# A change to a kernel

A Trainium2 kernel in Tile. Each change is traced through the code before it is run; then its result is given, and at the end why.

## The inputs

From the reference program:

~~~python
D_MODEL = 1024
BATCH = 1
SEQ = 2048
DEPTH = 1
EXPAND = 2
D_MIX = EXPAND * D_MODEL
D_CONV = D_MIX // 2
D_LRU = D_MIX - D_CONV
N_CONV_HEADS = 8
N_LRU_HEADS = 16
LRU_HEAD_DIM = D_LRU // N_LRU_HEADS
SHORT_CONV_WIDTH = 3
LRU_CONV_WIDTH = 4
RG_LRU_C = 8.0
RMS_EPS = 1e-6
IN_COLS = 4 * D_CONV + 2 * D_LRU
kernel_name = "hymba_shortconv_rglru_hybrid"
_drawn_inputs = setup_inputs
def setup_inputs(seed: int = 0) -> dict:
    key = jax.random.key(seed)
    ks = jax.random.split(key, 16)
    f32 = jnp.float32
    x = jax.random.normal(ks[0], (BATCH, SEQ, D_MODEL), f32)
    ln_g = 1.0 + 0.02 * jax.random.normal(ks[1], (D_MODEL,), f32)
    w_in = jax.random.normal(ks[2], (D_MODEL, IN_COLS), f32) * D_MODEL ** -0.5
    conv_w = jax.random.normal(ks[3], (SHORT_CONV_WIDTH, D_CONV), f32) * SHORT_CONV_WIDTH ** -0.5
    lru_conv_w = jax.random.normal(ks[4], (LRU_CONV_WIDTH, D_LRU), f32) * LRU_CONV_WIDTH ** -0.5
    lru_conv_b = 0.02 * jax.random.normal(ks[5], (D_LRU,), f32)
    w_a = jax.random.normal(ks[6], (N_LRU_HEADS, LRU_HEAD_DIM, LRU_HEAD_DIM), f32) * LRU_HEAD_DIM ** -0.5
    b_a = 0.02 * jax.random.normal(ks[7], (D_LRU,), f32)
    w_i = jax.random.normal(ks[8], (N_LRU_HEADS, LRU_HEAD_DIM, LRU_HEAD_DIM), f32) * LRU_HEAD_DIM ** -0.5
    b_i = 0.02 * jax.random.normal(ks[9], (D_LRU,), f32)
    a_init = jax.random.uniform(ks[10], (D_LRU,), f32, minval=0.9, maxval=0.999)
    lam = jnp.log(a_init) - jnp.log1p(-a_init)
    conv_out_g = 1.0 + 0.02 * jax.random.normal(ks[11], (D_CONV,), f32)
    lru_out_g = 1.0 + 0.02 * jax.random.normal(ks[12], (D_LRU,), f32)
    w_out = jax.random.normal(ks[13], (D_MIX, D_MODEL), f32) * D_MIX ** -0.5
    final_g = 1.0 + 0.02 * jax.random.normal(ks[14], (D_MODEL,), f32)
    return {"x": x, "ln_g": ln_g, "w_in": w_in, "conv_w": conv_w,
            "lru_conv_w": lru_conv_w, "lru_conv_b": lru_conv_b,
            "w_a": w_a, "b_a": b_a, "w_i": w_i, "b_i": b_i, "lam": lam,
            "conv_out_g": conv_out_g, "lru_out_g": lru_out_g,
            "w_out": w_out, "final_g": final_g}
def setup_inputs(seed=0):
    import zlib
    import numpy as np
    out = dict(_drawn_inputs(seed))
    spreads = {}
    factors = {'ln_g': 2.87,
     'b_a': 8.0,
     'b_i': 8.0,
     'conv_out_g': 32.34,
     'lru_out_g': 32.691,
     'final_g': 8.26,
     'lru_conv_b': 3.058}
    for name, (base, spread) in spreads.items():
        noise = np.random.default_rng([zlib.crc32(name.encode()), seed]).standard_normal(out[name].shape)
        drawn = base * np.exp(spread * noise) if base else spread * noise
        out[name] = __import__('jax').numpy.asarray(drawn.astype(out[name].dtype))
    for name, factor in factors.items():
        out[name] = (out[name] * factor).astype(out[name].dtype)
    return out
~~~

## The kernel

This version passes the check below. Parts that the changes do not touch are left out, as marked.

~~~python
from contextlib import ExitStack
import numpy as np
import concourse.bass as bass
import concourse.bacc as bacc
import concourse.tile as tile
from concourse import mybir
from concourse.bass_utils import run_bass_kernel_spmd
from concourse.masks import make_identity
from concourse._compat import with_exitstack
F32 = mybir.dt.float32
F32R = mybir.dt.float32r
AF = mybir.ActivationFunctionType
ALU = mybir.AluOpType
P = 128
D = 1024
S = 2048
C = 512
NC = S // C
NB = C // P
KT = D // P
# ... lines 21 to 28 left out
def hymba_kernel(ctx: ExitStack, tc: tile.TileContext, x, xt, w_in, par, lamc, w_gate, w_out, final_g, out):
    nc = tc.nc
    tp_ = ctx.enter_context(tc.tile_pool(name="tset", bufs=1))
    sp = ctx.enter_context(tc.tile_pool(name="sset", bufs=7))
    rawp = ctx.enter_context(tc.tile_pool(name="rawp", bufs=8))
    work = ctx.enter_context(tc.tile_pool(name="work", bufs=1))
# ... lines 35 to 37 left out
    pss = ctx.enter_context(tc.tile_pool(name="pss", bufs=2, space=bass.MemoryType.PSUM))
# ... lines 39 to 49 left out
        return work.tile([P, n], dt, tag=tag, bufs=bufs, name=name)
# ... lines 51 to 83 left out
    def make_klam():
        w = [small.tile([P, KT], F32, tag=f"kl{j}", name="kl") for j in range(4)]
        neg, s, s2, acc = w
        nc.vector.tensor_scalar(out=neg, in0=lam, scalar1=-1.0, scalar2=None, op0=ALU.mult)
# ... lines 88 to 90 left out
        return lambda: klam_rest(neg, s, s2, acc)
    def klam_rest(neg, s, s2, acc):
        nc.vector.tensor_scalar(out=acc, in0=s, scalar1=2.0, scalar2=None, op0=ALU.add)
        nc.vector.reciprocal(out=acc, in_=acc)
        nc.vector.tensor_tensor(out=s, in0=s, in1=acc, op=ALU.mult)
        nc.vector.tensor_tensor(out=s2, in0=s, in1=s, op=ALU.mult)
        nc.vector.tensor_scalar(out=acc, in0=s2, scalar1=1.0 / 15, scalar2=1.0 / 13,
                                op0=ALU.mult, op1=ALU.add)
        for k in (11, 9, 7, 5, 3):
            nc.vector.tensor_tensor(out=acc, in0=acc, in1=s2, op=ALU.mult)
            nc.vector.tensor_scalar(out=acc, in0=acc, scalar1=1.0 / k, scalar2=None, op0=ALU.add)
        nc.vector.tensor_tensor(out=acc, in0=acc, in1=s2, op=ALU.mult)
        nc.vector.tensor_tensor(out=acc, in0=acc, in1=s, op=ALU.mult)
        nc.vector.tensor_tensor(out=acc, in0=acc, in1=s, op=ALU.add)
        nc.vector.tensor_scalar(out=neg, in0=neg, scalar1=0.0, scalar2=None, op0=ALU.max)
        nc.vector.scalar_tensor_tensor(out=acc, in0=acc, scalar=2.0, in1=neg,
                                       op0=ALU.mult, op1=ALU.add)
        nc.vector.tensor_scalar(out=nklam, in0=acc, scalar1=4.0, scalar2=None, op0=ALU.mult)
        nc.vector.tensor_scalar(out=klam, in0=acc, scalar1=-8.0, scalar2=None, op0=ALU.mult)
    due = []
    work_on = [None]
    def at(slots, *fs):
        if slots == 0:
            for f in fs:
                f()
        else:
            due.append([slots, fs])
# ... lines 118 to 129 left out
    def low(v, hl, eng=None):
        tt(hl[1], v, hl[0].bitcast(F32), ALU.subtract, eng)
    held = [None]
    def defer(f):
        if held[0] is None:
            f()
        else:
            held[0].append(f)
    def release():
        fs, held[0] = held[0] or (), None
        for f in fs:
            f()
    def s_tile(dst, i):
        t = sp.tile([P, 2, C], F32R, tag="s", name="s")
        dst[i] = (t[:, 0, :], t[:, 1, :])
        return t
    def s_plan(n, r, dst):
        a11, a12, a21, a22 = r
        t, tiles = {}, {}
        def add(i):
            if i == 2:
                t[2] = aux("s1")
                tt(t[2], a21, a22, ALU.add)
            elif i == 1:
                t[1] = aux("s2")
                tt(t[1], t[2], a11, ALU.subtract)
            elif i == 3:
                tt(a21, a11, a21, ALU.subtract)
            else:
                tt(t[1], a12, t[1], ALU.subtract)
        def val(i):
            return {0: a11, 1: t.get(1), 2: t.get(2), 3: a21, 4: a12, 5: t.get(1), 6: a22}[i]
        def hi(i):
            tiles[i] = s_tile(dst, i)
            nc.scalar.copy(dst[i][0], val(i))
        def lo(i, eng=None):
# ... lines 166 to 172 stand in the diff
                lambda: (defer(lambda: hi(3)), lo(1)),
                lambda: (hi(2), lo(3), add(5)),
# ... lines 175 to 181 stand in the diff
    def s_loads(src, dst, order=ORDER, at_=ORDER):
        def one(i, q):
            tile_ = s_tile(dst, i)
            nc.sync.dma_start(tile_.bitcast(F32), src[q])
        return [lambda: None] + [lambda i=i, q=q: one(i, q) for i, q in zip(order, at_)]
    home = {i: i for i in range(7)}
    def t_tile(i, j):
        hi = tp_.tile([P, C], F32R, tag=f"th{home[i]}{j}", name="th")
        lo = tp_.tile([P, C], F32R, tag=f"tl{home[i]}{j}", name="tl")
        return hi, lo
    class TPrep:
        def __init__(self, j, r, dst):
            self.j, self.r, self.dst, self.t = j, r, dst, {}
        def val(self, i):
            b11, b12, b21, b22 = (self.r.get(n) for n in range(4))
            return {0: b11, 1: self.t.get(1), 2: self.t.get(2), 3: b12, 4: b21, 5: b22,
                    6: self.t.get(1)}[i]
        def hi(self, i, v=None):
            self.dst[i, self.j] = hl = t_tile(i, self.j)
            nc.scalar.copy(hl[0], self.val(i) if v is None else v)
        def lo(self, i, eng=None, v=None):
            low(self.val(i) if v is None else v, self.dst[i, self.j], eng)
    steps = [(kind, 0, k) for k in range(KT) for kind in "lab"]
    steps += [(kind, 1, k) for kind, k in zip("lablab", (0, 1, 1, 1, 0, 0))]
    steps += [(kind, 1, k) for k in range(2, KT) for kind in "lab"]
    steps += [("o", 0, m) for m in range(KT)]
    steps += [("o", 1, m) for m in (2, 3, 4, 5, 6, 7, 0, 1)]
    X_LATE = (0, 1)
    cols = {"l": (GLX, GLG), "a": (GC, GX), "b": (GB, GG)}
    def set_of(n):
        kind, h, _ = steps[n]
        return h + (2 if kind == "o" else 0)
    def opens(n):
        return n > 0 and set_of(n) != set_of(n - 1)
    def load_z(h, m, zr, wait):
        r = [piece("raw") for _ in range(4)]
        fs = []
        for i in range(2):
# ... lines 220 to 232 left out
            for q in range(2):
# ... lines 234 to 239 left out
                elif q == 1:
                    norms(z2, (1 - h) * KT, KT)
                zq = zq.rearrange("p (k t) -> p k t", k=NB)
                fs.append(lambda zz=zz, zq=zq: tt(zz, zz, zq, ALU.mult))
# ... lines 244 to 247 left out
    def load_s(n, d=2):
        kind, h, k = steps[n]
        if kind == "o":
            return load_z(h, k, True, d)[0]
        r = [piece("raw") for _ in range(4)]
        r[1], r[2] = r[2], r[1]
        for i in range(2):
            for q in range(2):
                nc.sync.dma_start(r[2 * i + q], w_in[cols[kind][i] + k, q])
        return r
# ... lines 258 to 274 left out
    def jobs():
        tjobs = [(t, j) for t in (2, 3) for j in range(NB)]
        for ph, m in ((0, 0), (0, 1), (1, 2), (1, 3)):
# ... lines 278 to 301 left out
            def more():
                if b:
# ... lines 304 to 307 left out
                    at(1, lambda: [nc.sync.dma_start(to[n], v) for n, v in enumerate((b22, b11, b12, b21))])
# ... lines 309 to 316 left out
            else:
                items = [(n, v, nothing) for n, v in enumerate((a12, a22, a11, a21))]
            for n, (i, v, after) in enumerate(items):
# ... lines 320 to 325 left out
                nc.scalar.copy(t[:, 0:C], v)
# ... lines 327 to 346 left out
    class Change:
# ... lines 348 to 356 left out
        def cut(self, todo):
            for i, j in todo:
                if (i, j) not in self.dst:
                    self.dst[i, j] = t_tile(i, j)
                nc.scalar.copy(self.dst[i, j][0], self.r[i, j])
            for i, j in todo:
                low(self.r[i, j], self.dst[i, j])
# ... lines 364 to 402 left out
        def of_w(self, q):
# ... lines 404 to 410 left out
            if q in (6, 7, 9, 15):
                self.place((3, 1, 2, 6)[(6, 7, 9, 15).index(q)])
# ... lines 413 to 415 left out
        def place(self, i):
            for j in range(NB):
                th, tl = self.dst[i, j] = t_tile(i, j)
                self.r[i, j] = tl.bitcast(F32)
                nc.sync.dma_start(self.r[i, j], td[self.t, j][(1, 2, 3, 6).index(i)])
# ... lines 421 to 426 left out
    def norm_rows(b):
# ... lines 428 to 430 left out
        nc.scalar.activation(out=junk, in_=x0[b], func=AF.Square, accum_out=ss)
        nc.scalar.activation(out=rs, in_=ss, func=AF.Sqrt, scale=1.0 / D, bias=eps)
        nc.vector.reciprocal(out=rs, in_=rs)
        nc.vector.tensor_scalar(out=x0[b], in0=x0[b], scalar1=rs, scalar2=0.0, op0=ALU.mult, op1=ALU.add)
# ... lines 435 to 438 left out
        for _ in range(n):
            nc.tensor.transpose(spun[0][:, 0:P], ident, ident)
    def turn(c, kt, dst, act):
        pool, tag = ((pss, "s"), (psu, "u"))[act]
        tp = pool.tile([P, C], F32, tag=tag, name="tp")
        for b in range(NB):
            nc.tensor.transpose(tp[:, b * P:(b + 1) * P], x0[c * NB + b][:, kt * P:(kt + 1) * P], ident)
        g = pt[:, LN_G + kt:LN_G + kt + 1]
        if act:
            nc.scalar.activation(out=dst, in_=tp, func=AF.Copy, scale=g)
        else:
            nc.vector.tensor_scalar(out=dst, in0=tp, scalar1=g, scalar2=None, op0=ALU.mult)
    def second_half():
        rs, rst = [small.tile([P, R], F32, tag=f"rs{n}", name="rs4") for n in range(2)]
        nc.vector.memset(rs, 1.0)
        def rows(c, b, ss):
            t = wt("hl", "xrow", bufs=HL)
            r0 = ((2 + c) * NB + b) * P
            nc.sync.dma_start(t, x[r0:r0 + P, :])
            at(3, lambda: nc.scalar.activation(out=t, in_=t, func=AF.Square, accum_out=ss[:, b:b + 1]))
        def root(c, ss):
            def store():
                for q in range(P // R):
                    nc.sync.dma_start(rsx[c][:, q * R:(q + 1) * R], rst[q * R:q * R + NB, :])
            nc.scalar.activation(out=rs[:, 0:NB], in_=ss, func=AF.Sqrt, scale=1.0 / D, bias=eps)
            at(1, lambda: nc.vector.reciprocal(out=rs[:, 0:NB], in_=rs[:, 0:NB]))
            at(1, lambda: nc.vector.transpose(rst, rs))
            at(3, store)
        def cols(c, kt):
            t2 = wt("hl", "xcol", bufs=HL)
            rb, t = t2[:, 0:C], t2[:, C:2 * C]
            nc.sync.dma_start(rb.rearrange("p (b q) -> p b q", b=NB),
                              rsx[c].rearrange("(o b) p -> o b p", o=1).broadcast_to((P, NB, P)))
            nc.sync.dma_start(t, xt[kt * P:(kt + 1) * P, (2 + c) * C:(3 + c) * C])
            at(3, lambda: nc.vector.scalar_tensor_tensor(
# ... lines 474 to 480 stand in the diff
                at(free.pop(0) - 7, lambda c=c, b=b: rows(c, b, ss[c]))
            at(free[0] - 6, lambda c=c: root(c, ss[c]))
        for c in range(2):
            for kt in range(KT):
                at(free.pop(1) - 7, lambda c=c, kt=kt: cols(c, kt))
    normed = [False, False]
    sums, summed = [None], [0]
    def head_norms(h):
        sm_ = sums[0]
        rt, = hl_tile("rt")
        rh, rl = rt[:, 0:C], rt[:, C:2 * C]
        d = 2 if h else 0
        at(6 + d, lambda: hl_done(1))
        v = {}
        def split():
            nc.scalar.copy(rh, sm_)
            tt(rl, sm_, rh.bitcast(F32), ALU.subtract)
        def add():
            v["ps"] = pss.tile([P, C], F32, tag="s", name="norm_ps")[:NR, 0:KT * R]
            parts = [(n, q) for n in range(2) for q in (rh, rl)]
            for m, (n, q) in enumerate(parts):
                nc.tensor.matmul(v["ps"], sel[n], q[:, (1 - n) * KT * R:(2 - n) * KT * R],
                                 start=m == 0, stop=m == 3)
        def root():
            v["rs"] = aux("hn")[:NR, 0:KT * R]
            nc.vector.transpose(v["rs"], v["ps"])
            nc.scalar.activation(out=v["rs"], in_=v["rs"], func=AF.Sqrt, scale=inv_hd, bias=eps[:NR])
        def store():
            for w in range(3):
                k0 = (w + 1) % 3 * KT
                for q in range(4):
                    p0 = w * R + q * 8
                    nc.sync.dma_start(
                        rsd[h].rearrange("i b k t -> (i b) k t")[:, k0:k0 + KT, q * R:(q + 1) * R],
                        v["rs"][p0:p0 + 8].rearrange("p (k r) -> p k r", k=KT))
# ... lines 516 to 531 left out
    def finish(d0, h, kt, y, sil, gain, to=None):
        z = sil if to is None else to
        def f1():
            nc.vector.scalar_tensor_tensor(out=z, in0=y, scalar=gain, in1=sil,
                                           op0=ALU.mult, op1=ALU.mult)
# ... lines 537 to 542 left out
        at(d0 + 2, lambda: nc.scalar.activation(out=y, in_=y, func=AF.Square))
        at(d0 + 3, lambda: head_sums(h, kt, y))
    def silu(g, late=0, eng=None):
# ... lines 546 to 550 left out
        at(4 + late, lambda: tt(g, g, sg[0], ALU.mult, eng or nc.gpsimd))
    def load_gate_w(k):
# ... lines 553 to 556 left out
        def part():
            nc.gpsimd.tensor_scalar(out=bh, in0=bd, scalar1=1.0, scalar2=0.0, op0=ALU.mult, op1=ALU.add)
            nc.gpsimd.tensor_tensor(out=bl, in0=bd, in1=bh.bitcast(F32), op=ALU.subtract)
        at(3, part)
# ... lines 561 to 563 left out
    def lru(h, k, late=0, early=0):
        o1 = wt("o1", "xl", n=N2 + 4)
# ... lines 566 to 568 left out
        else:
            nc.scalar.copy(o1[:, 0:4], hx[:, k, :])
# ... lines 571 to 576 left out
        def cj(j):
            nc.vector.scalar_tensor_tensor(out=v["u"], in0=o1[:, 1 + j:1 + j + N2], scalar=lw[j],
                                           in1=v["u"], op0=ALU.mult, op1=ALU.add)
        def keep():
            if h == 0:
                nc.scalar.copy(hx[:, k, :], o1[:, N2:N2 + 4])
        def sth():
            v["st"] = st = hl_tile("st", 2)
            at(6, lambda: hl_done(2))
            for j, hi in enumerate((LO, HI)):
                nc.scalar.copy(st[j][hi], v["u"][hi])
        def stl():
            st = v["st"]
            for i in range(2):
                sl = slice(i * C, (i + 1) * C)
                for j, (hi, lo) in enumerate(((LO, HI), (HI, LO))):
                    tt(st[j][lo, sl], v["u"][hi, sl], st[j][hi, sl].bitcast(F32), ALU.subtract)
        def gates(i):
# ... lines 595 to 598 left out
            for j in range(2):
                ps.append(pss.tile([P, C], F32, tag="s", name="gate"))
# ... lines 601 to 603 left out
        def sigs(i):
            sl = slice(i * C, (i + 1) * C)
            for j, (hi, lo) in enumerate(((LO, HI), (HI, LO))):
                for g_, src, bias in ((v["r"], hi, BA), (v["i"], lo, BI)):
                    nc.scalar.activation(out=g_[hi, sl], in_=v["ps"][j][src], func=AF.Sigmoid,
                                         bias=pt[src, bias + k:bias + k + 1])
        def s0():
            tt(v["u"], v["i"], v["u"], ALU.mult)
        def s1():
            v["T"] = wt("ig", "T", bufs=IG)
            nc.scalar.activation(out=v["T"], in_=v["r"], func=AF.Tanh, scale=nklam[:, k:k + 1])
        def s1b():
            nc.scalar.activation(out=v["r"], in_=v["r"], func=AF.Exp, scale=klam[:, k:k + 1])
        def s2():
            nc.scalar.activation(out=v["T"], in_=v["T"], func=AF.Sqrt)
        def s3():
            nc.vector.scalar_tensor_tensor(out=v["u"], in0=v["r"], scalar=1.0, in1=v["u"],
                                           op0=ALU.add, op1=ALU.mult)
        def s4():
            tt(v["u"], v["T"], v["u"], ALU.mult)
        def s5():
            r = v["r"]
            init = 0.0 if h == 0 else hl[:, k:k + 1]
            nc.vector.tensor_tensor_scan(out=r, data0=r, data1=v["u"], initial=init,
                                         op0=ALU.mult, op1=ALU.add)
# ... lines 629 to 634 left out
        def put(which, bank, other):
            dst = {11: o1[:, 4:4 + C], 12: o1[:, 4 + C:4 + N2], 21: g[:, 0:C], 22: g[:, C:N2]}[which]
            combine(dst, bank, other)
            if other is RAW:
                return
            if which == 12:
                at(1, c0)
                at(2, lambda: cj(1), lambda: cj(2), keep, gw)
                at(3, lambda: cj(3))
                for slots, *fs in ((5 - early, sth), (6 - early, stl), (8, lambda: gates(0)), (8, lambda: sigs(0)),
                                   (10, lambda: gates(1)), (11 - h - early, lambda: sigs(1)), (12, s1, s0),
                                   (13, s1b), (14, s2, s3), (15, s4), (16, s5), (17, out_)):
                    at(slots + late, *fs)
            if which == 21:
                silu(g, late, nc.vector if late or not h else None)
        return put
    RAW = "raw"
    def combine(dst, bank, other):
        if other is None or other is RAW:
            nc.scalar.copy(dst, bank)
        elif other is rsb.get(0):
            tt(dst, dst if bank is None else bank, other, ALU.mult)
# ... lines 657 to 660 left out
    def conv_a(h, k):
# ... lines 662 to 665 left out
        else:
            at(4, lambda: nc.scalar.copy(p[:, 2:4], hp[:, k, :]))
# ... lines 668 to 671 left out
        def mj(j):
            nc.vector.scalar_tensor_tensor(out=tcur["t"], in0=p[:, 2 + j:2 + j + N2], scalar=cw[j],
                                           in1=tcur["t"], op0=ALU.mult, op1=ALU.add)
        def keep():
            if h == 0:
                nc.scalar.copy(hp[:, k, :], p[:, 2 + N2:4 + N2])
        def put(which, bank, other):
            if which in (11, 12):
                combine(p[:, 4:4 + C] if which == 11 else p[:, 4 + C:4 + N2], bank, other)
            else:
                if which not in xx:
                    xx[which] = aux("xx")
                combine(xx[which], bank, other)
                if other is RAW:
                    return
            if which == 12:
                at(1, lambda: tt(p[:, 4 + C:4 + N2], p[:, 4 + C:4 + N2], xx[22], ALU.mult))
            if which == 21:
                tt(p[:, 4:4 + C], p[:, 4:4 + C], xx[21], ALU.mult)
                at(1, lambda: defer(m1))
                at(2, lambda: mj(1), lambda: mj(2), keep)
        return put
    def conv_b(h, k):
        g = wt("o2", "gb", bufs=O2)
        def put(which, bank, other):
            t = tcur["t"]
            if which == 11 and other is None:
                tt(t[:, 0:C], bank, t[:, 0:C], ALU.mult)
            elif which == 11:
                tt(other, bank, other, ALU.add)
                tt(t[:, 0:C], other, t[:, 0:C], ALU.mult)
            elif which == 12 and other is None:
                tt(t[:, C:N2], bank, t[:, C:N2], ALU.mult)
            elif which == 12:
                tt(other, bank, other, ALU.add)
                tt(t[:, C:N2], other, t[:, C:N2], ALU.mult)
            else:
                combine(g[:, 0:C] if which == 21 else g[:, C:N2], bank, other)
            if which == 21:
                silu(g, 0, None if h else nc.vector)
                finish(5 if h and k == KT - 1 else 6, h, k, t, g, pt[:, CG + k:CG + k + 1])
        return put
    fg = [None]
    sm_u2, sm_q1 = [None], [None]
    def outp(ph, m):
# ... lines 717 to 730 left out
        def rows(first, i):
            load(i)
            first.append(row(i))
        last = ph == 1 and m == 1
        if ph == 1 and m in X_LATE:
# ... lines 736 to 739 left out
            at(3 if last else 4, lambda: (add[0](), add.append(row(order[1]))))
            at(5 if last else 7, lambda: add[1]())
        elif ph == 1 or m not in X_LATE:
# ... lines 743 to 745 left out
        def fin(i):
# ... lines 747 to 756 left out
            def f1():
                nc.scalar.activation(out=xr[i], in_=ob[i], func=AF.Square, accum_out=rs)
                nc.scalar.activation(out=rs, in_=rs, func=AF.Sqrt, scale=1.0 / D, bias=eps)
            def f2():
                nc.vector.reciprocal(out=rs, in_=rs)
                nc.vector.scalar_tensor_tensor(out=ob[i], in0=ob[i], scalar=rs, in1=fg[0],
                                               op0=ALU.mult, op1=ALU.mult)
# ... lines 764 to 769 left out
        def put(which, bank, other):
            i, d = which // 10 - 1, which % 10 - 1
            combine(ob[i][:, d * C:(d + 1) * C], bank, other)
            if which == 12:
                fin(0)
            if which == 21:
                fin(1)
        half = [slice(d * C, (d + 1) * C) for d in range(2)]
        sq = [small.tile([P, 4], F32, tag="sq", bufs=2, name="sq") for _ in range(2)] if last else None
        def square(i, d, n):
            nc.scalar.activation(out=xr[i][:, half[d]], in_=ob[i][:, half[d]], func=AF.Square,
                                 accum_out=sq[i][:, n:n + 1])
        def bias(i):
            nc.vector.tensor_scalar(out=sq[i][:, 1:2], in0=sq[i][:, 0:1], scalar1=1.0 / D, scalar2=EPS,
                                    op0=ALU.mult, op1=ALU.add)
# ... lines 785 to 791 left out
        def scaled(i, d):
            nc.vector.scalar_tensor_tensor(out=ob[i][:, half[d]], in0=ob[i][:, half[d]], scalar=sq[i][:, 3:4],
                                           in1=fg[0][:, half[d]], op0=ALU.mult, op1=ALU.mult)
            store(i, d, nc.sync)
        def put_last(which, bank, other):
# ... lines 797 to 801 left out
                tt(xr[1][:, half[0]], xr[1][:, half[0]], sm_u2[0], ALU.add)
                tt(xr[0][:, half[0]], xr[0][:, half[0]], sm_q1[0], ALU.add)
            elif which == 11:
                square(0, 0, 0)
                bias(1)
                tt(ob[1][:, half[1]], ob[1][:, half[1]], fg[0][:, half[1]], ALU.mult)
            elif which == 12:
                square(0, 1, 2)
                bias(0)
                root(0)
                scaled(0, 0)
            else:
                square(1, 0, 2)
                scaled(0, 1)
                root(1)
                scaled(1, 0)
                nc.scalar.activation(out=ob[1][:, half[1]], in_=ob[1][:, half[1]], func=AF.Copy,
                                     scale=sq[1][:, 3:4])
                store(1, 1, nc.scalar)
        return put_last if last else put
    def mm(bank, S_, T_, i, j, start, stop, more=False, k=None):
        sh, sl = S_[i]
        th, tl = T_[i if k is None else k, j]
        js = slice(j * P, (j + 1) * P)
        for n, (a, b) in enumerate(((sh, th), (sh, tl), (sl, th))):
            nc.tensor.matmul(bank, a[:, js], b, start=start and n == 0, stop=stop and n == 2,
                             skip_group_check=more)
    def bank(s=False):
        if s:
            return pss.tile([P, C], F32, tag="s", name="bank")
        return psu.tile([P, C], F32, tag="u", name="bank")
    def sm(tag):
        return small.tile([P, C], F32, tag=tag, name=tag)
    N = len(steps)
    T = {}
# ... lines 837 to 842 stand in the diff
            kind, h, k = steps[n]
# ... lines 844 to 850 stand in the diff
                order = dict(order=BLOCKS, at_=range(4) if kind == "o" else BLOCKS)
            elif opens(n - 1):
                order = dict(order=AFTER, at_=AFTER)
            plan[n] = s_loads(src, Sn[n], **order) if src is not None else s_plan(n, load_s(n, d), Sn[n])
    def prep(n, s):
        if n < N:
            plan[n][s]()
    ENG = mybir.EngineType
    g = nc.gpsimd
    with tc.manual_schedule(engines={ENG.PE, ENG.Activation, ENG.DVE, ENG.Pool, ENG.SP}):
        spin(34)
        klam_late = make_klam()
        Wr = [[piece("raw") for _ in range(4)] for _ in range(2)]
        tr = [{} for _ in range(NB)]
        raw0 = [wt("hl", "traw", bufs=HL) for _ in range(NB)]
        for j in range(NB):
            for i in range(2):
                tr[j][2 * i] = raw0[j][:, i * C:(i + 1) * C]
        def get_w(m, i):
            half, q = divmod(i, 2)
            nc.sync.dma_start(Wr[m][i], w_in[cols[steps[m][0]][half] + steps[m][2], q])
        def get_x(kt):
            nc.sync.dma_start(tr[kt % NB][kt // NB * 2], xt[kt * P:(kt + 1) * P, 0:C])
        for f, *v in ((get_w, 0, 0), (get_x, 0), (get_w, 0, 2), (get_x, 1), (get_x, 2), (get_x, 3),
                      (get_w, 0, 1), (get_x, 4), (get_w, 0, 3), (get_x, 5), (get_x, 6), (get_x, 7),
                      (get_w, 1, 0), (get_w, 1, 2), (get_w, 1, 1), (get_w, 1, 3)):
            f(*v)
        for b in range(NB, 2 * NB):
            nc.sync.dma_start(x0[b], x[b * P:(b + 1) * P, :])
        xh = [[tp_.tile([P, C], F32, tag=f"{t}2{b}", name="xh") for t in ("th", "tl")] for b in range(NB)]
        for b in range(NB):
            for n in range(2):
                nc.sync.dma_start(xh[b][n], x[b * P:(b + 1) * P, n * C:(n + 1) * C])
        Sp = [{} for _ in range(PLAIN)]
        Tp = [TPrep(j, tr[j], T) for j in range(NB)]
        S0 = {}
        def s_hi(m, i, eng=None):
            if m == 1 and i == 3:
                Sp[m][i] = t_tile(1, 3)
            else:
                t = s_tile(Sp[m], i)
                if m == 0:
                    S0[i] = t
            if eng is None:
                nc.scalar.copy(Sp[m][i][0], Wr[m][i])
            else:
                eng.tensor_scalar(out=Sp[m][i][0], in0=Wr[m][i], scalar1=1.0, scalar2=None, op0=ALU.mult)
        def s_lo(m, i, eng=None):
            low(Wr[m][i], Sp[m][i], eng)
        def gain(kt):
            return pt[:, LN_G + kt:LN_G + kt + 1]
        def raw_hi(kt, eng=None):
            i, j = kt // NB * 4, kt % NB
            T[i, j] = t_tile(i, j)
            if eng is None:
                nc.scalar.activation(out=T[i, j][0], in_=tr[j][i // 2], func=AF.Copy, scale=gain(kt))
            else:
                eng.tensor_scalar(out=T[i, j][0], in0=tr[j][i // 2], scalar1=gain(kt), scalar2=None, op0=ALU.mult)
        def raw_lo(kt):
            i, j = kt // NB * 4, kt % NB
            nc.vector.scalar_tensor_tensor(out=T[i, j][1], in0=tr[j][i // 2], scalar=gain(kt),
                                           in1=T[i, j][0].bitcast(F32), op0=ALU.mult, op1=ALU.subtract)
        s_hi(0, 0, nc.vector)
        raw_hi(0, nc.vector)
        s_lo(0, 0)
        s_hi(0, 2)
        raw_lo(0)
        s_lo(0, 2)
        for kt in range(1, NB):
            raw_hi(kt)
            raw_lo(kt)
        s_hi(0, 1)
        s_lo(0, 1)
# ... lines 924 to 936 stand in the diff
            t = T[ts[part], j]
            order = ((a, 0, 0), (b, 0, 0), (a, 1, 0), (b, 1, 0), (a, 0, 1), (b, 0, 1)) if spread else (
                (a, 0, 0), (a, 0, 1), (a, 1, 0), (b, 0, 0), (b, 0, 1), (b, 1, 0))
            for n, ((bk, s), w, v) in enumerate(order):
                first = part == 0 and j == 0 and (n < 2 if spread else n % 3 == 0)
                last = part == 1 and j == NB - 1 and n % 3 == 2
                nc.tensor.matmul(bk, s[w][:, j * P:(j + 1) * P], t[v], start=first, stop=last,
                                 skip_group_check=True)
        raw = [[bank(), bank()] for _ in range(2)]
        for part in range(2):
            for j in range(NB):
                products(0, raw[0], part, j, (0, 4), j == 0)
        for b in range(NB, 2 * NB):
            norm_rows(b)
        lru0 = lru(0, 0)
        lru0(11, raw[0][0], RAW)
        lru0(21, raw[0][1], RAW)
        def second(j):
            for n, tag in ((1, "tl6"), (3, "th6")):
                tr[j][n] = tp_.tile([P, C], F32, tag=f"{tag}{j}", name="traw")
            for i in range(2):
                turn(1, j + i * NB, tr[j][2 * i + 1], i)
            B12 = T[3, j] = t_tile(3, j)
# ... lines 960 to 980 stand in the diff
        conv0 = conv_a(0, 0)
        conv0(21, raw[1][1], RAW)
        def roots():
            ps = pss.tile([P, C], F32, tag="s", name="rsb")
            for b in range(NB):
                nc.tensor.transpose(ps[:, b * P:(b + 1) * P], rs0[:, b:b + 1].broadcast_to((P, P)), ident)
            rsb[0] = sm("rr")
            nc.scalar.copy(rsb[0], ps)
        def scaled(j):
            for i in (0, 4):
                v = tr[j][i // 2]
# ... lines 992 to 1012 stand in the diff
        lru0(22, c22, None)
        lru0(12, c12, None)
        second_half()
        bits = []
        def bit(j):
            b11, b12, b21, b22 = (tr[j][n] for n in range(4))
            def copy(i, v):
                T[i, j] = t_tile(i, j)
                nc.scalar.copy(T[i, j][0], v)
            return [lambda: tt(b11, b12, b11, ALU.subtract),
                    lambda: (copy(2, b11), tt(b12, b22, b12, ALU.subtract)),
                    lambda: (tt(b22, b22, b11, ALU.subtract), low(b11, T[2, j])),
                    lambda: (copy(1, b22), last(j), low(b22, T[1, j]))]
        t6 = {}
        def last(j):
            t6[j] = aux("t6") if j == 3 else sm(("q1", "u2", "rr")[j])
            tt(t6[j], tr[j][2], tr[j][3], ALU.subtract)
        for j in range(NB):
            bits += bit(j)
        def do_bits(n):
            for f in bits[:n]:
                f()
            del bits[:n]
        def plain(m, order, after):
            cc = {}
            for s, which in enumerate(order):
                cc[which] = bank()
                aa, (ku, kl) = (0, 2)[which // 10 - 1], ((0, 4), (3, 5))[which % 10 - 1]
                for part in range(2):
                    tick()
                    after(2 * s + part)
                    for j in range(NB):
                        mm(cc[which], Sp[m], T, aa + part, j, part == 0 and j == 0,
                           part == 1 and j == NB - 1, k=(ku, kl)[part])
                yield which, cc[which]
        def after1(s):
            s_hi(2, (2, 3, 0, 1)[s])
            do_bits(2)
            s_lo(2, (2, 3, 0, 1)[s])
            if s == 2:
                conv0(11, raw[1][0], rsb[0])
                conv0(22, kept[22], None)
        kept = {}
        for which, b in plain(1, (22, 12), after1):
# ... lines 1057 to 1078 stand in the diff
            S_ = Sn[n]
            last = n + 1 == N
            new = not last and set_of(n + 1) != set_of(n)
            soon = n + 2 < N and set_of(n + 2) != set_of(n + 1)
            put = lru(h, k, 2) if opens(n) and kind == "l" else consumer[kind](h, k)
            if n == 3 * KT + 6:
                work_on[0] = jobs()
            if opens(n):
                cc = {}
                for s, (which, i, t) in enumerate(((12, 1, 5), (22, 3, 5), (11, 1, 4), (21, 3, 4),
                                                   (11, 0, 0), (12, 0, 7), (22, 2, 7), (21, 2, 0))):
                    tick()
                    change.slot(8 + s)
                    if s in (0, 3, 4, 6):
                        prep(n + 1, (3, 4, 5, 6)[(0, 3, 4, 6).index(s)])
                    first = which not in cc
                    if first:
                        cc[which] = bank()
                    for j in range(NB):
                        mm(cc[which], S_, T, i, j, first and j == 0, not first and j == NB - 1, k=t)
                    if not first:
                        put(which, cc[which], None)
                    if s == 4:
                        load_next(n + 2, 4)
                continue
            late = opens(n - 1)
            bk = {}
            slots = (0, 6) + ORDER[1:] if not late else AFTER
            if kind != "o" and n > 1 and opens(n - 2):
                slots = (0, 3, 1, 6, 2, 4, 5)
            for s in range(6 if late else 8 if new or last else 7):
                i = slots[s]
                place[0] = {"l": 0, "a": 7, "b": 14}.get(kind, 0) + s
                if i == 2 and slots[3] == 6:
                    held[0] = []
                tick()
# ... lines 1115 to 1121 left out
                if late:
                    if i != 1 or kind != "o":
                        change.slot(16 + s)
                    if s == 0:
                        prep(n, 7)
                elif n > 0 and opens(n - 2):
                    if s == 0:
                        prep(n, 5)
                        prep(n, 6)
                    elif s == 2:
                        prep(n, 7)
                elif s == 0:
                    held[0] = []
                    prep(n, 6)
                elif s == 2:
                    prep(n, 7)
                if new and s > 0:
                    if s in (1, 3, 4, 5):
                        prep(n + 1, (1, 3, 4, 5).index(s) + 1)
                    elif s > 5:
                        prep(n + 2, s - 5)
                elif s > 0:
                    if i == 2 and not late and held[0] is None or i == 1 and late:
                        held[0] = []
                    if i != 2 or kind != "o" or not late:
                        prep(n + 1, s - 1)
                if s == 3:
                    load_next(n + 2, 3 if late else 4)
                if i == 6 and not late and s < 4:
                    if pend is not None:
# ... lines 1152 to 1155 left out
                        for j in range(NB):
                            mm(B, S6, T, 6, j, alone and j == 0, j == NB - 1, not alone)
# ... lines 1158 to 1164 left out
                for j in range(NB):
                    mm(bk[b], S_, T, i, j, first and j == 0, j == NB - 1, not first)
                if i == 0:
                    q1 = sm_q1[0] = sm("q1")
                    nc.scalar.copy(q1, bk["A"])
                    release()
                elif i == 1:
                    u2 = sm_u2[0] = sm(("u2", "rr")[n % 2])
                    nc.scalar.copy(u2, bk["A"])
                    release()
                    if late and kind == "o":
                        change.slot(16 + s)
                elif i == 2:
                    rr = sm(("rr", "u2")[n % 2])
                    nc.scalar.copy(rr, bk["A"])
                    release()
                    put(22, bk["B"], rr)
                    if late:
                        put(12, bk["D"], rr)
                        if kind == "o":
                            prep(n + 1, s - 1)
                elif i == 4:
                    put(11, bk["C"], q1)
                elif i == 5 and not late:
                    put(12, bk["A"], None)
                elif i == 6:
                    put(21, bk["B"], u2)
            if new:
                T = T2
            elif not last:
                pend = (S_, bk["B"], put, u2)
# ... lines 1196 to 1201 left out
def kernel(**inputs):
# ... lines 1203 to 1212 left out
    host = {
        "x": a["x"].reshape(S, D),
        "xt": a["x"].reshape(S, D).T,
# ... lines 1216 to 1225 left out
    for name, v in host.items():
        v = np.ascontiguousarray(v)
        arrays[f"in_{name}_dram"] = v
        args.append(nc.dram_tensor(f"in_{name}_dram", v.shape, mybir.dt.from_np(v.dtype),
                                   kind="ExternalInput").ap())
    args.append(nc.dram_tensor("out_0_dram", (S, D), F32, kind="ExternalOutput").ap())
# ... lines 1232 to 1235 left out
~~~

## The check

Each version is built for the chip and then run in the instruction-level simulator with its race detector on. The run must end, and the outputs must be finite and agree with the reference within bounds. A version can fail by a data race, a semaphore race, a deadlock, NaN or inf, wrong values, a read of memory that it has not written, or a refusal by the build. The simulator fills memory that was never written with NaN and refuses most reads of bytes that still belong to an earlier tile. Tile gives a tile its slot at its first write; tiles of one tag take their slots in the order in which the code first writes them, while other ready work may be reordered; a deadlock over slots is found when the kernel is built.

## Change 1, to the kernel above

~~~diff
--- before.py
+++ after.py
@@ -166,7 +166,7 @@
             low(val(i), dst[i], eng)
             if PLAIN <= n < 3 * KT:
                 at(3 if eng else 2, lambda: nc.sync.dma_start(sd[n][i], tiles[i].bitcast(F32)))
-        g = nc.gpsimd if PLAIN < n < 3 * KT else None
+        g = nc.gpsimd if PLAIN + 6 < n < 3 * KT else None
         return [lambda: (add(2), add(1)),
                 lambda: (hi(0), lo(0, g), add(3)),
                 lambda: defer(lambda: hi(1)),
@@ -175,7 +175,7 @@
                 lambda: (hi(4), lo(4, g), lo(2)),
                 lambda: defer(lambda: hi(5)),
                 lambda: (hi(6), lo(6, g), lo(5))]
-    PLAIN = 3
+    PLAIN = 4
     ORDER = (0, 1, 3, 2, 4, 5, 6)
     AFTER = (0, 4, 5, 1, 3, 2, 6)
     BLOCKS = (1, 3, 0, 2)
@@ -474,7 +474,7 @@
                 out=t, in0=t, scalar=pt[:, LN_G + kt:LN_G + kt + 1], in1=rb,
                 op0=ALU.mult, op1=ALU.mult))
             at(5, lambda: nc.sync.dma_start(xnd[c][kt], t))
-        free = [21 * k + s - 2 for k in range(KT) for s in (2, 15, 17, 20) if 21 * k + s > 20]
+        free = [21 * k + s + 2 for k in range(KT) for s in (2, 15, 17, 20) if 21 * k + s > 20]
         ss = [small.tile([P, NB], F32, tag="ss4", bufs=2, name="ss4") for _ in range(2)]
         for c in range(2):
             for b in range(NB):
@@ -837,6 +837,8 @@
     Sn = {}
     plan = {}
     consumer = {"l": lru, "a": conv_a, "b": conv_b, "o": outp}
+    redone = [n for n, (kind, h, k) in enumerate(steps) if h == 1 and kind != "o" and
+              0 < 3 * k + "lab".index(kind) < PLAIN]
     def load_next(n, d=2):
         if n < N:
             Sn[n] = {}
@@ -844,7 +846,7 @@
             src = None
             if kind == "o":
                 src = so[h, k] if (h, k) in made else None
-            elif h == 1 and (k > 0 or kind == "l"):
+            elif h == 1 and n not in redone:
                 src = sd[3 * k + "lab".index(kind)]
             order = {}
             if opens(n):
@@ -924,13 +926,13 @@
         raw_hi(4)
         raw_lo(4)
         s_hi(0, 3)
-        s_lo(0, 3, g)
+        s_lo(0, 3)
         for kt in range(NB + 1, 2 * NB):
             raw_hi(kt)
             raw_lo(kt)
         for i in (0, 2, 1, 3):
             s_hi(1, i)
-            s_lo(1, i, g if i > 1 else None)
+            s_lo(1, i)
         klam_late()
         def products(m, cc, part, j, ts, spread=False):
             a, b = ((cc[n], Sp[m][2 * n + part]) for n in range(2))
@@ -960,21 +962,17 @@
             nc.scalar.copy(B12[0], tr[j][1])
             Tp[j].hi(5)
             low(tr[j][1], B12)
-            Tp[j].lo(5, g)
+            Tp[j].lo(5)
         for part in range(2):
             for j in range(NB):
-                if part == 1 and j == 2:
-                    second(0)
+                if part == 1 and j > 1:
+                    second(j - 2)
                 products(1, raw[1], part, j, (0, 4))
         rs0, rest = [small.tile([P, NB], F32, tag="ss4", bufs=2, name="ss0") for _ in range(2)]
         for b in range(NB):
             for n in range(2):
                 v, acc = xh[b][n], (rs0, rest)[n][:, b:b + 1]
-                if n:
-                    nc.vector.scalar_tensor_tensor(out=v, in0=v, scalar=1.0, in1=v, op0=ALU.mult, op1=ALU.mult,
-                                                   accum_out=acc)
-                else:
-                    nc.scalar.activation(out=v, in_=v, func=AF.Square, accum_out=acc)
+                nc.scalar.activation(out=v, in_=v, func=AF.Square, accum_out=acc)
         tt(rs0, rs0, rest, ALU.add)
         nc.scalar.activation(out=rs0, in_=rs0, func=AF.Sqrt, scale=1.0 / D, bias=eps)
         nc.vector.reciprocal(out=rs0, in_=rs0)
@@ -992,21 +990,29 @@
                 nc.vector.scalar_tensor_tensor(out=v, in0=v, scalar=gain(j + i), in1=rsb[0],
                                                op0=ALU.mult, op1=ALU.mult)
                 Tp[j].hi(i)
-                Tp[j].lo(i, g)
+        def scaled_lo(j):
+            for i in (0, 4):
+                Tp[j].lo(i)
         Wr.append(load_s(2))
         for i in range(4):
             nc.sync.dma_start(sd[0][i], S0[i].bitcast(F32))
         c12, c22 = bank(), bank()
         for j in range(NB):
-            if j + 1 < NB:
-                second(j + 1)
+            if j + 2 < NB:
+                second(j + 2)
             if j == 2:
                 roots()
                 lru0(11, None, rsb[0])
                 lru0(21, None, rsb[0])
-            if j >= 2:
-                scaled(2 * j - 4)
-                scaled(2 * j - 3)
+                scaled(0)
+                scaled(1)
+            if j == 3:
+                scaled_lo(0)
+                scaled(2)
+                scaled_lo(1)
+                scaled(3)
+                scaled_lo(2)
+                scaled_lo(3)
             for cc, n in ((c12, 0), (c22, 2)):
                 mm(cc, Sp[0], T, n, j, j == 0, False, k=3)
                 mm(cc, Sp[0], T, n + 1, j, False, j == NB - 1, k=5)
@@ -1057,22 +1063,40 @@
             kept[which] = b
         conv0(12, kept[12], None)
         conv0(21, None, rsb[0])
-        load_next(3)
+        Wr.append(load_s(3))
         def after2(s):
-            do_bits(2)
-            if s in (1, 2, 3, 4, 6, 7):
-                prep(3, (0, 1, 2, 3, 0, 4, 5)[s - 1])
-            if s >= 4:
-                j = s - 4
-                for i, v in ((3, tr[j][1]), (6, t6[j])):
-                    T[i, j] = t_tile(i, j)
-                    nc.scalar.copy(T[i, j][0], v)
-                for i, v in ((3, tr[j][1]), (6, t6[j])):
-                    low(v, T[i, j])
+            if s % 2 == 0:
+                s_hi(3, (2, 3, 0, 1)[s // 2])
+            do_bits(1)
+            if s % 2 == 0:
+                s_lo(3, (2, 3, 0, 1)[s // 2])
+            if s > 5:
+                for j in (2 * s - 12, 2 * s - 11):
+                    T[6, j] = t_tile(6, j)
+                    nc.scalar.copy(T[6, j][0], t6[j])
+                    low(t6[j], T[6, j])
         put = conv_b(0, 0)
         for which, b in plain(2, (22, 12, 11, 21), after2):
             put(which, b, None)
         load_next(4)
+        def after3(s):
+            if s in (1, 2, 3, 4, 6, 7):
+                prep(4, (0, 1, 2, 3, 0, 4, 5)[s - 1])
+            if s >= 6:
+                js = (2 * s - 12, 2 * s - 11)
+                for j in js:
+                    T[3, j] = t_tile(3, j)
+                    nc.scalar.copy(T[3, j][0], tr[j][1])
+                for j in js:
+                    low(tr[j][1], T[3, j])
+        put = lru(0, 1)
+        for which, b in plain(3, (11, 12, 22, 21), after3):
+            if which == 12:
+                kept[0] = b
+            else:
+                put(which, b, None)
+        put(12, kept[0], None)
+        load_next(5)
         pend = None
         for n in range(PLAIN, N):
             kind, h, k = steps[n]
~~~

### Trace

1. The hunks in order.
 - `s_plan`: `g` becomes gpsimd only for `10 < n < 24`. `PLAIN` goes from 3 to 4, which touches `Sp`, the `sd` stores and the loop start.
 - `second_half`: `free` slots move by +4.
 - `redone` is new and selects which h=1 steps are rebuilt instead of loaded from `sd`.
 - Prologue: `s_lo(0, 3)` and `s_lo(1, i)` move from gpsimd to vector.
 - `second(j - 2)` now runs for j = 2 and 3, and `Tp[j].lo(5)` is on vector. The squares are all on scalar.
 - `scaled` is split into `scaled` and `scaled_lo`, with a new order.
 - `Wr.append(load_s(3))` adds four "raw" pieces. `after2` is rewritten: `s_hi(3, ..)`, `s_lo(3, ..)`, and T[6,j] (tags `th6j`, `tl6j`).
 - `after3` is new: preps of step 4 and T[3,j] (tags `th3j`, `tl3j`). `plain(3, ...)` drives `lru(0, 1)`.

2. `PLAIN = 4` and the step list. Steps run l0, a0, b0, l1, a1, ..., so step 3 is `lru(0, 1)`, which matches the added `put = lru(0, 1)`. The loop starts at 4 with `load_next(4)` and `load_next(5)` done, and calls `load_next(n + 2)` = 6 first. `after3` preps step 4 with indices 0,1,2,3 at s=1..4, then 4 and 5 at s=6 and 7. The loop then gives `prep(n, 6)` at s=0 and `prep(n, 7)` at s=2. All eight entries run once.

3. Does an h=1 step read an `sd` entry that nobody stored? Stores exist for `PLAIN <= n < 24` and for `sd[0]` from `S0`. Entries 1, 2 and 3 are missing. `redone` covers `0 < 3k + index < 4`, that is a0, b0 and l1, at n = 28, 29 and 27. The other h=1 steps load stored entries, so this agrees.

4. Does the rebuilt step 27 find its tiles? At n=26 the slots are (0,3,1,6,2,4,5). `prep(27, 2)` runs at s=3, where `held[0]` is None after the release at i=1, so `hi(1)` runs at once. At s=4 `held[0] = []`, `hi(3)` is deferred and `lo(1)` uses the existing `dst[1]`. `release()` after i=2 writes `hi(3)`, and `lo(3)` follows at s=5. Entries 6 and 7 run in n=27 at s=0 and s=2. The order of the "s" tiles stays 0,1,3,2,4,5,6. Consistent.

5. `second` and `scaled`. `second(0)` runs at j=2 and `second(1)` at j=3 of part 1. The later loop calls `second(2)` at j=0 and `second(3)` at j=1. All four precede their uses of T[3,j] and T[5,j] by `mm(..., k=3)` and `k=5` at that j. `scaled(0..3)` happens at j=2 and 3, after `roots()`, and each `scaled_lo(j)` follows its `scaled(j)`, so `self.dst[i, j]` exists. T[0] and T[4] are read next in `plain(1, ...)` for 11 or 21 only, or `plain(2, ...)`. No gap.

6. Squares on scalar: `activation(... Square, accum_out=acc)` on fp32 SBUF is the same form for both n. `low` on vector in place of gpsimd is an ordinary subtract. Both are legal.

7. Slots of "s" (`bufs=7`). Sp[0] writes 0,2,1,3 and Sp[1] writes 0,2,1 (its i=3 is `t_tile(1, 3)`), seven in all. Sp[2] writes 2,3,0,1 into the Sp[0] slots. Sp[3] writes 2,3,0 into the Sp[1] slots, free after `plain(1)`, and 1 into the slot of Sp[2][2]. Is that last one a cycle? `s_hi(3, 1)` is at s=6 of `after2`; Sp[2][2] is last read by the part 0 products of 21, emitted just after. The scalar copy waits for TensorE, and those products need T[0,j], an old Sp[2] tile and a bank whose evacuations were emitted earlier. It is a stall rather than a cycle.

8. Bits. `after1` does 8 of the 16, and `after2` does one per call, s=0..7. `last(2)` runs at s=3 and `last(3)` at s=7, ahead of `for j in (2 * s - 12, 2 * s - 11)`, which takes j=0,1 at s=6 and j=2,3 at s=7. So `t6[j]` is always written before it is copied.

9. T[3,j] in `after3`. `plain(3)` orders 11, 12, 22, 21, and T[3] (ku=3) is last used for 22 part 0, call 4. T[3,j] is rewritten at calls 6 and 7, where 21 uses T[0] and T[4]. The tag `th3j` therefore frees in time. The source is `tr[j][1]`, changed by `tt(b12, b22, b12, ALU.subtract)` in the bits.

10. Which slot holds `tr[j][1]`? `second` sets `for n, tag in ((1, "tl6"), (3, "th6"))` with `tr[j][n] = tp_.tile([P, C], F32, tag=f"{tag}{j}", ...)`. So `tr[j][1]` is tag `tl6j` and `tr[j][3]` is `th6j`, in `tp_` with `bufs=1`.

11. `t_tile(6, j)` allocates `tag=f"th{home[i]}{j}"` and `tag=f"tl{home[i]}{j}"`. With `home = {i: i for i in range(7)}` these are the same `th6j` and `tl6j`; no printed line of the prologue alters `home`. Hence T[6,j] succeeds `tr[j][3]` (hi) and `tr[j][1]` (lo).

12. Trace j=0 after the change. At `after2` s=6, `nc.scalar.copy(T[6, j][0], t6[j])` takes `th60`; the last readers of `tr[0][3]` are `last(0)` and `low(b22, T[1, 0])`, both done in `after1`, so it passes. Then `low(t6[j], T[6, j])` first writes `tl60` on VectorE. It needs `tr[0][1]` released. Are all accessors of `tr[0][1]` already issued? No: `after3` s=6 still has `nc.scalar.copy(T[3, j][0], tr[j][1])` and `low(tr[j][1], T[3, j])`.

13. The removed loop had both reads of `tr[j][1]`, the hi copy and `low(v, T[i, j])` for i=3, ahead of the lo write for i=6. That order is gone: the new write comes a whole plain step before the reads. Could the reads overtake? `low(tr[j][1], T[3, j])` is on VectorE too, inside `tc.manual_schedule(engines={... DVE ...})`, behind the waiting write in that queue. The Trainium skill's PSUM page states that the VectorE queue is strict FIFO. So the write waits for a read that stands behind it, for j = 0, 1, 2 and 3 alike.

14. Remaining places. `put(12, kept[0], None)` after 21 reorders `lru`, whose deferred work starts at 12, with `g` and the bank still held; two banks live at once is no more than `plain(1)` keeps. `free` moving by +4 keeps the entries positive after `- 7`. Nothing here precedes step 13.

15. Weighing: steps 2 to 9 show the step bookkeeping intact. The fault of steps 10 to 13 is certain on every schedule: the lo half of T[6,j] needs the only `tl6j` slot while `tr[j][1]` has later readers, one on the same queue. Tile tracks slots, so no bytes are overwritten silently; the cycle should be met when slots are assigned at build. A deadlock is the forecast.

Verdict before the run: it deadlocks (chance of passing: 4 in 100).

### Result

The version deadlocked.

~~~text
DeadlockException: Deadlock detected!
Tile p_1208 (needed by I-1270, InstMemset from kernel.py::665) is waiting for a slot of tag 'o1' of pool 'work' (bufs=1); all of that tag's slots are held by xl_1033.
Tile tl_976 (needed by I-978, InstTensorTensor from kernel.py::129) is waiting for a slot of tag 'tl60' of pool 'tset' (bufs=1); all of that tag's slots are held by traw_475.
If the tiles on a line above must be live at the same time, raise bufs= for their tag or give some of them another tag.
  line 1256, in kernel: with tile.TileContext(nc) as tc:
~~~

## Trying a fix

Steps 10 to 13 found it: `tl_976` is the lo half of T[6, 0], first written by I-978 in `low`, and `traw_475` is `tr[0][1]`, still unread by `after3`. `p_1208` behind `xl_1033` likely only follows. T[6, j] must be written after both `tr[j][1]` reads, for every j.

~~~diff
--- before.py
+++ after.py
@@ -1071,9 +1071,4 @@
             if s % 2 == 0:
                 s_lo(3, (2, 3, 0, 1)[s // 2])
-            if s > 5:
-                for j in (2 * s - 12, 2 * s - 11):
-                    T[6, j] = t_tile(6, j)
-                    nc.scalar.copy(T[6, j][0], t6[j])
-                    low(t6[j], T[6, j])
         put = conv_b(0, 0)
         for which, b in plain(2, (22, 12, 11, 21), after2):
@@ -1090,4 +1085,8 @@
                 for j in js:
                     low(tr[j][1], T[3, j])
+                for j in js:
+                    T[6, j] = t_tile(6, j)
+                    nc.scalar.copy(T[6, j][0], t6[j])
+                    low(t6[j], T[6, j])
         put = lru(0, 1)
         for which, b in plain(3, (11, 12, 22, 21), after3):
~~~

Each `tl6j` write now stands behind the copy and the subtract that read `tr[j][1]`, and T[6, j] is still ready before step 4 reads it. The price is that `t6[j]` lives through `plain(3)`. The tags q1, u2 and rr are next taken in the loop, but `aux("t6")` now overlaps the `aux` tiles of step 4's plan. The number of `aux` slots is not printed, so that is the main risk. Chance of passing: 77 in 100.

The patched version passed the check.

The run confirms the reordering and that the `aux` slots suffice. The patch leaves every use of the tag `o1` as it was, so the wait of `p_1208` for `xl_1033` did only follow. That said, the patched version was not run on a chip. The patch cures the fault but moves more than needed: "T[6, j] must be written after both `tr[j][1]` reads" holds only for the lo half. The hi half takes `th6j`, whose readers come before the copy in `after2`. Making both halves of T[6, j] during `plain(2)` is given up.

## Why change 1 failed

A slot is taken at first write, and tiles of one tag are first written in code order, as The check states. With the single slot of `tl6j`, every read of the earlier tile must therefore be able to run before the next tile's first write. Before the change, the loop in `after2` issued both reads of `tr[j][1]` ahead of the second `low`, which kept these lines safe.

On a chip. The build stops while the instructions are being ordered, so no program exists and nothing reaches a chip.

The trace in hindsight. The forecast was right, for the right cause. Steps 10 to 13 decided it.

Step 1 is false in saying that `s_lo(1, i)` moves from gpsimd for every `i`: the removed `g if i > 1 else None` gave gpsimd only i = 2 and 3. Nothing later rests on it.

Step 5 is false in "read next in `plain(1, ...)` for 11 or 21 only": `plain(1, (22, 12), after1)` has neither, so it uses T[3] and T[5] alone, and the T[0] and T[4] that `scaled` writes are first read by a matmul in `plain(2, ...)`, for 11. The conclusion there is unharmed.

Step 7 has no ground for putting Sp[3][1] "into the slot of Sp[2][2]". The products of 11 read Sp[2][0] and Sp[2][1] for the last time in calls 4 and 5, before the write at call 6, so a slot comes free without waiting for the products of 21. Its conclusion, that there is no cycle, stands.

Step 11 rests on `home` not being altered in left-out lines; the first result settles that for `tl60`. Step 14's bank count rests on a left-out pool size. The failing run did not test it; the patched version passed with that order of banks unchanged, and with `free` still at `+ 2`, so neither hid a second fault for the check.

To carry over. When a change moves the first write of a tile that needs a slot still held by an earlier tile of its tag, list the uses of that earlier tile, including those the change postpones to a later helper. Check that none of them waits for the write, either by standing behind it in an in-order queue, as here, or through a chain of waits over other engines or tiles.
